# A change to a kernel

A Trainium2 kernel in raw Bass. Each change is traced through the code before it is run; then its result is given, and at the end why.

## The inputs

From the reference program:

~~~python
D_MODEL = 1024
BATCH = 1
SEQ = 512
DEPTH = 1
PLE_DIM = 256
NSA_HEADS = 8
NSA_GROUPS = 2
NSA_HPG = NSA_HEADS // NSA_GROUPS
HEAD_DIM = 64
CMP_LEN = 32
CMP_STRIDE = 16
CMP_HIDDEN = 256
SEL_LEN = 64
SEL_TOP = 16
WINDOW = 512
Q_BLOCK = 128
FORCE_SCORE = 1e4
CONV_CH = 512
CONV_WIDTH = 31
D_FF = 2816
FFN_CONV_WIDTH = 3
EPS = 1e-6
NEG = -1e30
NSA_Q = NSA_HEADS * HEAD_DIM
NSA_KV = 3 * 2 * NSA_GROUPS * HEAD_DIM
NSA_GATE = 3 * NSA_HEADS
CONV_IN = 2 * CONV_CH
MERGE = 2 * D_MODEL
N_IN = NSA_Q + NSA_KV + NSA_GATE + CONV_IN + MERGE
IN_SPLITS = (NSA_Q, NSA_Q + NSA_KV, NSA_Q + NSA_KV + NSA_GATE, NSA_Q + NSA_KV + NSA_GATE + CONV_IN)
DEPTH_2 = 2
N_MIXERS = 2
N_HEADS = 16
HEAD_DIM_2 = D_MODEL // N_HEADS
CONV_WIDTH_2 = 3
D_FF_2 = 4 * D_MODEL
N_ATTN = (DEPTH_2 + 1) // 2
N_CONV = DEPTH_2 // 2
RMS_EPS = 1e-6
NEG_INF = -1e30
_drawn_inputs = setup_inputs
def setup_inputs(seed=0):
    out = dict(first_inputs(seed))
    for name, value in second_inputs(seed + 1).items():
        if name != "x":
            out[name + "_2"] = value
    return out
def setup_inputs(seed=0):
    import zlib
    import numpy as np
    out = dict(_drawn_inputs(seed))
    spreads = {}
    factors = {'cmp_pos_k': 64.0,
     'cmp_pos_v': 8.0,
     'conv_b': 2.876,
     'conv_ln_b': 5.488,
     'b_conv_out': 3.117,
     'ffn_conv_b': 2.696,
     'g_ple': 5.619}
    for name, (base, spread) in spreads.items():
        noise = np.random.default_rng([zlib.crc32(name.encode()), seed]).standard_normal(out[name].shape)
        drawn = base * np.exp(spread * noise) if base else spread * noise
        out[name] = __import__('jax').numpy.asarray(drawn.astype(out[name].dtype))
    for name, factor in factors.items():
        out[name] = (out[name] * factor).astype(out[name].dtype)
    return out
~~~

## The kernel

This version passes the check below. Parts that the changes do not touch are left out, as marked.

~~~python
import math
from contextlib import ExitStack
import numpy as np
import concourse.bass as bass
from concourse import mybir
P = 128
S = 512
D = 1024
DC = D // P
HD = 64
NEG = -1e30
EPS = 1e-6
RAW = 3
RING = 3
ROT = 7
NB = 7
UW = 1024
CONV_TAPS = 31
PAD = CONV_TAPS - 1
CT = 4
NC1 = 31
NCP = 32
# ... lines 23 to 28 stand in the diff
F32 = mybir.dt.float32
F32R = mybir.dt.float32r
# ... lines 31 to 34 left out
def layout_units():
    u, at = 0, {}
    def stage(name, n):
# ... lines 38 to 51 stand in the diff
    for kind, p in ffn_order(len(FF1_PARTS)):
        stage(f"ffn_{kind}{p}", 2 * FF1_PARTS[p] if kind == "up" else 8)
    stage("ple0", 10)
    stage("forget", 1)
    stage("fox", 24)
    stage("fox_out", 8)
    for kind, p in ffn_order(len(FF2_PARTS)):
        stage(f"mlp1_{kind}{p}", 8)
    stage("ple1", 10)
    stage("conv3", 24)
    stage("conv3_out", 8)
    for kind, p in ffn_order(len(FF2_PARTS)):
        stage(f"mlp2_{kind}{p}", 8)
# ... lines 65 to 70 stand in the diff
    U = layout_units()
    return U["pairs"] + 5 * (p - 1) if p else U["q0"]
def ffn_order(parts):
    order = [("up", 0)]
    for p in range(1, parts):
        order += [("up", p), ("down", p - 1)]
# ... lines 77 to 93 stand in the diff
        if u not in embeds:
            bank[u] = at % ROT
# ... lines 96 to 98 left out
        bank[u] = u % 2
# ... lines 100 to 104 left out
    before, holder = {}, {}
    for u in sorted(bank):
# ... lines 107 to 112 stand in the diff
FOX_AHEAD = 16
# ... lines 114 to 120 left out
    for u0 in sorted(groups):
# ... lines 122 to 132 left out
NVEC = _n
def build(nc, x_in, p_in, weights, vectors, out):
    U = layout_units()
    GROUPS = group_sizes()
    BANK, BANK_BEFORE = bank_table()
    SLOT_DONE = slot_table(GROUPS)
    with ExitStack() as ctx:
        def sb(name, shape, dt=F32, scope=ctx):
            tile = scope.enter_context(nc.sbuf_tensor(name, shape, dt))
            rest = -(-(-math.prod(shape[1:]) // 8) * 8) % LINE
            if rest:
                scope.enter_context(nc.sbuf_tensor(name + "_rest", [P, rest], F32))
            return tile
        def sem(name):
            return ctx.enter_context(nc.semaphore(name))
        w_raw = sb("w_raw", [P, RAW, UW])
        w_hi = sb("w_hi", [P, RING, UW], F32R)
        w_lo = sb("w_lo", [P, RING, UW], F32R)
        X = sb("resid", [P, DC, S])
        xg_hi = sb("xg_hi", [P, DC, S], F32R)
        xg_lo = sb("xg_lo", [P, DC, S], F32R)
        R = sb("inv_rms", [P, 1, S])
        with ExitStack() as sel:
            prob_s = sb("prob_s", [P, 2, 1280], scope=sel)
        sq = sb("sq", [P, 2, S])
        sq_sum = sb("sq_sum", [P, 1, S])
        T = sb("tile_a", [P, 2, S])
        T2 = sb("tile_b", [P, 2, S])
        vec = sb("vec", [P, NVEC])
        ident = sb("ident", [P, P])
# ... lines 163 to 166 left out
        ones = sb("ones", [P, P])
# ... lines 168 to 170 left out
        eps_col = sb("eps_col", [P, 1])
        rms_c = sb("rms_c", [P, 2, QB])
        token = sb("token", [P, 14])
        head_sel = sb("head_sel", [P, 8])
        m1 = ExitStack()
        conv_acc = sb("conv_acc", [P, CT, S], scope=m1)
        with ExitStack() as early:
            sb("before_glu", [P, S], scope=early)
            glu = sb("glu", [P, CT, PAD + S], scope=early)
# ... lines 180 to 182 left out
        with ExitStack() as early:
            cmask = sb("cmask", [P, QB, NCP], scope=early)
            own = sb("own", [2 * NC1, P], scope=early)
            causal = sb("causal", [P, P], scope=early)
            hid = sb("hid", [2 * NC1, 2, 2 * P], scope=early)
            hid_hi = sb("hid_hi", [P, 2, 2, 2 * NC1], F32R, early)
            hid_lo = sb("hid_lo", [P, 2, 2, 2 * NC1], F32R, early)
# ... lines 190 to 196 stand in the diff
            kk_lo = sb("kk_lo", [P, 2, S], F32R, att)
            vv_hi = sb("vv_hi", [P, 2, 2, QB, P], F32R, att)
            vv_lo = sb("vv_lo", [P, 2, 2, QB, P], F32R, att)
            kc_f = sb("kc_f", [P, NCP], scope=att)
            kc_hi = sb("kc_hi", [P, NCP], F32R, att)
            kc_lo = sb("kc_lo", [P, NCP], F32R, att)
            vc_f = sb("vc_f", [2 * NC1, P], scope=att)
            vc_hi = sb("vc_hi", [2 * NC1, P], F32R, att)
            vc_lo = sb("vc_lo", [2 * NC1, P], F32R, att)
            gates = sb("gates", [P, QB, 32], scope=att)
            q_hi = sb("q_hi", [P, 2, S], F32R, att)
            q_lo = sb("q_lo", [P, 2, S], F32R, att)
            prob_c = sb("prob_c", [P, 2, QB, 2, NC1], scope=att)
# ... lines 210 to 215 stand in the diff
        y_hi = sb("y_hi", [P, DC, S], F32R, m1)
# ... lines 217 to 251 left out
        ps = ctx.enter_context(nc.psum_tensor("ps", [P, 8, S], F32))
        w_loaded = [sem(f"w_loaded{s}") for s in range(RAW)]
        w_hi_ready = sem("w_hi_ready")
        w_ready = sem("w_ready")
        unit_done = sem("unit_done")
# ... lines 257 to 263 stand in the diff
            sem(f"norm_{n}") for n in ("ssq", "rms", "inverse", "broadcast", "r"))
        prep_hi, prep_lo = sem("prep_hi"), sem("prep_lo")
        post_t, post_x = sem("post_t"), sem("post_x")
        final_x = sem("final_x")
        def stage_sems(stage, *names):
            return {n: sem(f"{stage}_{n}") for n in names}
        s_glu = stage_sems("glu", "t", "sig", "pad")
        s_cmp = stage_sems("cmp", "dup", "blk", "hi", "lo", "gelu", "turned", "ghi", "glo", "out", "khi", "klo")
        s_kv = stage_sems("kv", "hi", "lo", "turned", "zero")
        s_gate = stage_sems("gate", "sig", "turned", "ready")
        s_mrg = stage_sems("merge", "sig", "conv")
# ... lines 275 to 280 left out
        s_fg = stage_sems("forget", "dve", "act")
# ... lines 282 to 285 left out
        def vcol(name, i, n=1):
            return vec[:, ds(i + VEC[name], n)]
# ... lines 288 to 293 left out
        def _(sp):
            def load(u):
                slot = u % RAW
                if u >= RAW:
                    sp.wait_ge(w_ready, u - RAW + 1)
# ... lines 299 to 312 stand in the diff
                sp.dma_start(out[:, m:m + 1, :], X[:, m:m + 1, :]).then_inc(out_stored, 16)
            sp.wait_ge(out_stored, 16 * DC)
        @block.gpsimd
        def _(pool):
            pool.memset(ident[:], 0.0).then_inc(c_pool, 1)
# ... lines 318 to 341 left out
            def low(u):
                slot = u % RING
                pool.wait_ge(w_hi_ready, u + 1)
                pool.tensor_tensor(w_lo[:, slot, :], w_raw[:, u % RAW, :], w_hi[:, slot, :].bitcast(F32),
                                   ALU.subtract).then_inc(w_ready, 1)
            def add_squares(n, m0, m1):
                for m in range(m0, m1):
                    pool.wait_ge(squared, DC * (n - 1) + m + 1)
# ... lines 350 to 356 stand in the diff
                    low(u)
# ... lines 358 to 372 left out
        def _(pe):
            def three(o, w, x, wl, xl, start, stop):
                pe.matmul(o, w, x, start=start, stop=False)
                pe.matmul(o, w, xl, start=False, stop=False)
                return pe.matmul(o, wl, x, start=False, stop=stop)
            def wblock(u, k):
                return w_hi[:, u % RING, k * P:(k + 1) * P], w_lo[:, u % RING, k * P:(k + 1) * P]
            def weights_here(u):
                pe.wait_ge(w_ready, u + 1)
# ... lines 382 to 395 left out
            def unit(u, xh=xg_hi, xl=xg_lo, n=DC, ready=None):
                part(u, 0, n, xh, xl, n, ready)
            def group(u0, k0, k1, xh=xg_hi, xl=xg_lo, ready=None, tiles=None):
                size = GROUPS[u0]
                for k in range(k0, k1):
                    if ready is not None:
# ... lines 402 to 408 stand in the diff
                        wh, wl = wblock(u, pos)
                        mm = three(ps[:, BANK[u0 + t], :], wh, xh[:, k, :], wl, xl[:, k, :], k == 0, k == DC - 1)
                        if k == DC - 1:
                            mm.then_inc(unit_done, 1)
# ... lines 413 to 427 left out
            def group_and_norm(u0, n, ready):
                size = GROUPS[u0]
                group(u0, 0, DC - 1, ready=ready)
                group(u0, DC - 1, DC, ready=ready, tiles=(0, size - 3))
# ... lines 432 to 469 stand in the diff
            for half in range(2):
                wh, wl = wblock(uu, half)
                three(ps[:, 4, 0:2 * NC1], wh, hid_hi[:, 0, half, :], wl, hid_lo[:, 0, half, :], half == 0, half == 1)
            for half in range(2):
                cols = slice(2 * P + half * P, 2 * P + (half + 1) * P)
# ... lines 475 to 491 stand in the diff
                n = (qi + 1) * P
                qs = slice(qi * P, n)
# ... lines 494 to 558 left out
            def values(b, kb):
# ... lines 560 to 566 stand in the diff
            for j in range(9):
                b = j - 1
                for i in range(QB):
# ... lines 570 to 575 left out
                    elif i == 0:
                        pe.wait_ge(s_ln["sum"], 3)
                        pe.wait_ge(A1["exps"], 64)
# ... lines 579 to 584 stand in the diff
                        elif b:
                            values(b - 1, QB - 1)
# ... lines 587 to 807 left out
        def _(dve):
            def scaled(u, out, done=bank_free):
                dve.wait_ge(unit_done, u + 1)
                dve.tensor_tensor(out, ps[:, BANK[u]:BANK[u] + 1, :], R[:], ALU.mult).then_inc(done, 1)
            def bank(u):
                return ps[:, BANK[u]:BANK[u] + 1, :]
            def low(out, x, hi, done):
                dve.tensor_tensor(out, x, hi.bitcast(F32), ALU.subtract).then_inc(done, 1)
# ... lines 816 to 833 left out
            for n, key in enumerate(("exps", "lo", "olo", "probs")):
                dve.memset(token[:, n + 1:n + 2], 0.0).then_inc(A2[key], CREDIT)
            dve.memset(token[:, 9:10], 0.0).then_inc(s_mrg["sig"], CREDIT)
            dve.wait_ge(c_dve, 1)
            for t in (vv_hi, vv_lo):
                for hd in range(2):
                    other = t[:, hd, :, :, (1 - hd) * HD:(2 - hd) * HD].rearrange("p a b c -> p (a b) c")
# ... lines 841 to 847 stand in the diff
                    add_square(1, m)
# ... lines 849 to 891 stand in the diff
                        o = blk[:, kv, 8 * half:8 * half + 8, g * NC1:(g + 1) * NC1]
# ... lines 893 to 935 stand in the diff
            def query_low(p):
# ... lines 937 to 953 stand in the diff
            def normalise(A, e, i, par, st, pr, qi, gate=None):
# ... lines 955 to 967 left out
            def head_normalise(A, s, qi, st, probs, gate=None):
# ... lines 969 to 971 left out
                for hd in range(2):
                    row = probs[:, hd, P_OFF[qi]:P_OFF[qi] + (qi + 1) * P]
                    dve.tensor_scalar(row, row, st[:, 2, hd, qi:qi + 1], None if gate is None else gate(hd), ALU.mult,
                                      ALU.bypass if gate is None else ALU.mult).then_inc(A["probs"], 1)
# ... lines 976 to 982 stand in the diff
                    query_low(counted[1])
# ... lines 984 to 1025 left out
            def ln_add(ct):
                dve.wait_ge(s_mrg["conv"], (ct + 1) * CONV_TAPS)
                if ct > 1:
                    dve.wait_ge(s_ln["sum"], ct - 1)
                x = conv_acc[:, 0, :] if ct == 1 else ln_sum[:]
                dve.tensor_tensor(ln_sum[:], x, conv_acc[:, ct, :], ALU.add).then_inc(s_ln["sum"], 1)
            def ln_squares(ct):
                dve.wait_ge(s_ln["sq"], ct + 1)
                if ct == 0:
                    dve.tensor_copy(T[:, 1, :], sq[:, 0, :]).then_inc(s_ln["acc"], 1)
                else:
                    dve.wait_ge(s_ln["acc"], ct)
                    dve.tensor_tensor(T[:, 1, :], T[:, 1, :], sq[:, ct % 2, :], ALU.add).then_inc(s_ln["acc"], 1)
            acc4 = [conv_acc[:, ct, :] for ct in range(CT)]
# ... lines 1040 to 1055 stand in the diff
                        head_normalise(A1, QB * j + i, i, stat, (prob_s, prob_w)[br],
                                       lambda hd: gates[:, i, 8 * (1 + br) + 4 * hd + p:8 * (1 + br) + 4 * hd + p + 1])
                    if b >= 0:
                        if i == 0 and b % 2:
                            cmp_low(b // 2)
# ... lines 1061 to 1068 stand in the diff
                            dve.tensor_tensor(acc4[ct], acc4[ct], ps[:, 2, :], ALU.subtract).then_inc(s_ln["cent"], 1)
                    elif j == 8 and i < 3:
# ... lines 1071 to 1157 left out
                def add(m):
                    if m:
                        add_square(norm_n + 1, m)
# ... lines 1161 to 1294 left out
                def add(m):
                    dve.wait_ge(post_t, DC * k + m + 1)
                    dve.tensor_tensor(X[:, m:m + 1, :], X[:, m:m + 1, :], after[m % 2], ALU.add).then_inc(post_x, 1)
# ... lines 1298 to 1364 left out
        def _(act):
            def copy_hi(out, x, done, scale=1.0):
                act.activation(out, x, ACT.Copy, scale=scale).then_inc(done, 1)
            split = [0]
            def highs(n):
                for u in range(split[0], min(n, U["end"])):
                    if u >= RING:
                        name, count = SLOT_DONE[u - RING]
                        act.wait_ge(group_used if name == "group_used" else unit_done, count)
                    act.wait_ge(w_loaded[u % RAW], 16 * (u // RAW + 1))
                    act.activation(w_hi[:, u % RING, :], w_raw[:, u % RAW, :], ACT.Copy).then_inc(w_hi_ready, 1)
                split[0] = max(split[0], min(n, U["end"]))
            def bank(u):
                return ps[:, BANK[u]:BANK[u] + 1, :]
            def taken(u):
                act.wait_ge(bank_free, u + 1)
            def square_in_bank(n, x, m):
                if m > 1:
                    act.wait_ge(summed, (DC - 1) * (n - 1) + m - 1)
                act.activation(sq_sum[:] if m == 0 else ps[:, NB:NB + 1, :], x, ACT.Square).then_inc(squared, 1)
            def square(n, m):
                if m > 2:
                    act.wait_ge(summed, (DC - 1) * (n - 1) + m - 2)
                act.activation(sq_sum[:] if m == 0 else sq[:, m % 2:m % 2 + 1, :], X[:, m:m + 1, :], ACT.Square).then_inc(squared, 1)
            def prep_high(m, g):
                act.activation(xg_hi[:, m:m + 1, :], X[:, m:m + 1, :], ACT.Copy, scale=g).then_inc(prep_hi, 1)
            def norm_root(n):
                act.wait_ge(ssq_done, n)
                act.activation(rms_c[:, 0, :], ps[:, NB, 0:QB], ACT.Sqrt, bias=eps_col[:]).then_inc(rms_done, 1)
# ... lines 1394 to 1462 stand in the diff
                               bias=st[:, 0, par, qi:qi + 1], accum_out=st[:, 1, par, qi:qi + 1]).then_inc(A["exps"], 1)
            def turned_hi(A, e, b, pt, kb):
                act.wait_ge(A["turned"], e + 1)
# ... lines 1466 to 1496 left out
                act.activation(tiles, tiles, ACT.Sigmoid).then_inc(s_mrg["sig"], 1)
# ... lines 1498 to 1743 left out
def _pack(w, rows=None, cols=None):
    w = w if cols is None else w[:, cols]
    k, n = w.shape
    return w.reshape(k // P, P, n // P, P).transpose(2, 1, 0, 3).reshape(n // P, P, k)
def _full(t):
    return np.concatenate([t, np.zeros((*t.shape[:-1], UW - t.shape[-1]), t.dtype)], -1) if t.shape[-1] < UW else t
def _weights(a):
    U = layout_units()
    f = np.float32
    w_in = a["w_in"][0]
    kv0 = 4 * P
    gates0, conv0 = kv0 + 768, kv0 + 768 + 24
    merge0 = conv0 + 1024
    out = []
    def add(stage, t):
        assert len(out) == U[stage], stage
# ... lines 1760 to 1781 stand in the diff
    up, down = a["w_up"][0], a["w_down"][0]
# ... lines 1783 to 1805 left out
    for u0, n in group_sizes().items():
# ... lines 1807 to 1844 left out
~~~

## The check

Each version is built for the chip and then run in the instruction-level simulator with its race detector on. The run must end, and the outputs must be finite and agree with the reference within bounds. A version can fail by a data race, a semaphore race, a deadlock, NaN or inf, wrong values, a read of memory that it has not written, or a refusal by the build. The simulator fills memory that was never written with NaN and refuses most reads of bytes that still belong to an earlier tile.

## Change 1, to the kernel above

~~~diff
--- before.py
+++ after.py
@@ -23,6 +23,7 @@
 FF1_PARTS = (8, 8, 6)
 FF2_PARTS = (8, 8, 8, 8)
 QB = S // P
+X_PARTS = ((0, 1), (1, 2), (2, 4), (4, 6), (6, 8))
 P_OFF = (0, 128, 384, 768)
 CREDIT = 2
 LINE = 64
@@ -38,14 +39,13 @@
         nonlocal u
         at[name] = u
         u += n
-    stage("glu", 8)
     stage("cmp_in", 4)
-    stage("cmp_hidden", 8)
-    stage("keys", 2)
+    stage("glu", 4)
+    stage("hidden_k", 8)
+    stage("hidden_v", 8)
+    stage("q0", 1)
     stage("cmp_out", 1)
-    stage("values", 2)
     stage("gates", 1)
-    stage("q0", 1)
     stage("pairs", 19)
     stage("mix", 8)
     stage("w_out", 8)
@@ -65,6 +65,13 @@
     stage("ple2", 10)
     at["end"] = u
     return at
+def glu_unit(t):
+    U = layout_units()
+    return U["glu"] + t if t < 4 else U["hidden_k"] + 2 * (t - 4) + 1
+def hidden_unit(kv, i):
+    return layout_units()[("hidden_k", "hidden_v")[kv]] + 2 * i
+def kv_unit(n):
+    return layout_units()["hidden_v"] + 2 * n + 1
 def merge_unit(m):
     return layout_units()["pairs"] + m + min(m // 4 + 1, 3)
 def query_unit(p):
@@ -77,17 +84,21 @@
     return order + [("down", parts - 1)]
 def group_sizes():
     U = layout_units()
-    sizes = {"glu": 5, "w_out": 2, "ffn_up0": 4, "forget": 4, "fox_out": 2, "mlp1_up0": 5, "conv3": 5, "conv3_out": 3,
+    sizes = {"cmp_in": 5, "w_out": 2, "ffn_up0": 4, "forget": 4, "fox_out": 2, "mlp1_up0": 5, "conv3": 5, "conv3_out": 3,
              "mlp2_up0": 5}
     return {**{U[stage]: n for stage, n in sizes.items()}, U["ple1"] + 2: 5, U["ple2"] + 2: 5}
 def bank_table():
     U = layout_units()
     bank = {}
-    for u in range(U["glu"], U["cmp_hidden"]):
-        bank[u] = (u - U["glu"]) % ROT
-    for u in range(U["keys"], U["w_out"]):
-        if u != U["cmp_out"]:
-            bank[u] = u % 2
+    for i in range(4):
+        bank[U["cmp_in"] + i] = i
+    for t in range(8):
+        bank[glu_unit(t)] = (4, 5, 6, 0, 1, 2, 3, 0)[t]
+    for n in range(4):
+        bank[kv_unit(n)] = (1, 2, 3, 0)[n]
+    bank[U["q0"]], bank[U["gates"]] = 2, 0
+    for u in range(U["pairs"], U["w_out"]):
+        bank[u] = u % 2
     embeds = {U[f"ple{n}"] + i for n in range(3) for i in range(2)}
     at = 0
     for u in range(U["w_out"], U["forget"]):
@@ -107,6 +118,9 @@
         before[u] = holder.get(bank[u])
         holder[bank[u]] = u
     return bank, before
+EARLY_TAPS = 62
+EARLY_IDLE = 8
+LN_ADD = ((0, 1), (4, 0), (7, 3))
 NSA_FILL = [((2, 2),) * 4] + [((2, 2),) * 4, ((2, 2, 2), (2, 1), (2, 2), (2, 1))] * 4
 def nsa_made(j, i):
     return sum(sum(map(sum, phase)) for phase in NSA_FILL[:j]) + sum(map(sum, NSA_FILL[j][:i + 1]))
@@ -190,7 +204,6 @@
             kv_dup = sb("kv_dup", [P, 4, S], scope=early)
             blk = sb("blk", [P, 2, 16, 2 * NC1], scope=early)
             blk_hi = sb("blk_hi", [P, 2, 16, 2 * NC1], F32R, early)
-            blk_lo = sb("blk_lo", [P, 2, 16, 2 * NC1], F32R, early)
         merge = sb("merge", [P, 16, S], scope=m1)
         with ExitStack() as att:
             kk_hi = sb("kk_hi", [P, 2, S], F32R, att)
@@ -210,6 +223,8 @@
             c_stat = sb("c_stat", [P, 4, 2, QB], scope=att)
             prob_w = sb("prob_w", [P, 2, 1280], scope=att)
             stat = sb("stat", [P, 3, 2, QB], scope=att)
+            with ExitStack() as early:
+                blk_lo = sb("blk_lo", [P, 2, 16, 2 * NC1], F32R, early)
             pt_hi = sb("pt_hi", [P, 2, S], F32R, att)
             pt_lo = sb("pt_lo", [P, 2, S], F32R, att)
             ln_sum = sb("ln_sum", [P, S], scope=att)
@@ -257,7 +272,9 @@
         group_used = sem("group_used")
         bank_free = sem("bank_free")
         vec_loaded, p_loaded, out_stored = (sem(n) for n in ("vec_loaded", "p_loaded", "out_stored"))
-        x_loaded = [sem(f"x_loaded{c}") for c in range(DC // 2)]
+        x_loaded = [sem(f"x_loaded{c}") for c in range(len(X_PARTS))]
+        first_loaded, first_hi, first_ready = sem("first_loaded"), sem("first_hi"), sem("first_ready")
+        gain_loaded = sem("gain_loaded")
         c_pool, c_dve, c_act = sem("const_pool"), sem("const_dve"), sem("const_act")
         squared, summed = sem("squared"), sem("summed")
         ssq_done, rms_done, inv_done, bcast_done, r_done = (
@@ -299,14 +316,17 @@
                 sp.dma_start(w_raw[:, slot:slot + 1, :].rearrange("p a n -> p (a n)"),
                              weights[ds(u, 1)].rearrange("a p n -> (a p) n")).then_inc(w_loaded[slot], 16)
             def load_x(c):
-                sp.dma_start(X[:, 2 * c:2 * c + 2, :], x_in[:, 2 * c:2 * c + 2, :]).then_inc(x_loaded[c], 16)
+                a, b = X_PARTS[c]
+                sp.dma_start(X[:, a:b, :], x_in[:, a:b, :]).then_inc(x_loaded[c], 16)
             load_x(0)
-            sp.dma_start(vec[:], vectors).then_inc(vec_loaded, 16)
-            load(0)
+            sp.dma_start(w_raw[:, 0, UW // 2:UW], weights[0, :, UW // 2:UW]).then_inc(w_loaded[0], 16)
             load_x(1)
+            load(1)
             load_x(2)
             load_x(3)
-            for u in range(1, U["end"]):
+            load_x(4)
+            sp.dma_start(vec[:, DC:NVEC], vectors[:, DC:NVEC]).then_inc(vec_loaded, 16)
+            for u in range(2, U["end"]):
                 load(u)
             for m in range(DC):
                 sp.wait_ge(post_x, 5 * DC + m + 1)
@@ -350,7 +370,12 @@
                     if m > 1:
                         pool.wait_ge(summed, (DC - 1) * (n - 1) + m - 1)
                     pool.tensor_tensor(sq_sum[:], sq_sum[:], sq[:, m % 2:m % 2 + 1, :], ALU.add).then_inc(summed, 1)
-            u = 0
+            for half in range(2):
+                cols = slice(half * UW // 2, (half + 1) * UW // 2)
+                pool.wait_ge(first_hi if half == 0 else w_hi_ready, 1)
+                pool.tensor_tensor(w_lo[:, 0, cols], w_raw[:, 0, cols], w_hi[:, 0, cols].bitcast(F32),
+                                   ALU.subtract).then_inc(first_ready if half == 0 else w_ready, 1)
+            u = 1
             for n, u0, embed in ((5, U["forget"], False), (7, U["mlp1_up0"], False), (9, U["ple1"] + 2, True),
                                  (11, U["conv3"], False), (13, U["mlp2_up0"], False), (15, U["ple2"] + 2, True)):
                 while u < u0 + (2 if embed else 3):
@@ -402,7 +427,9 @@
                         ready(k)
                     for t in range(*(tiles or (0, size))):
                         u, pos = u0 + (k * size + t) // DC, (k * size + t) % DC
-                        if pos == 0:
+                        if u == 0 and pos == 0:
+                            pe.wait_ge(first_ready, 1)
+                        elif pos == (DC // 2 if u == 0 else 0):
                             weights_here(u)
                         if k == 0:
                             bank_here(u0 + t)
@@ -432,38 +459,56 @@
                 norm_sums(n)
                 group(u0, DC - 1, DC, tiles=(size - 3, size))
                 norm_spread(n)
+            pe.wait_ge(c_dve, 4)
+            for _ in range(EARLY_IDLE):
+                pe.matmul(ps[:, 0, 0:P], ones[:], ones[:], start=True, stop=True)
             pe.wait_ge(c_pool, 16)
-            pe.wait_ge(c_dve, 4)
-            u0 = U["glu"]
+            u0 = U["cmp_in"]
             group(u0, 0, 5, ready=prepared(0))
             norm_sums(1)
             group(u0, 5, 7, ready=prepared(0))
             norm_spread(1)
             group(u0, 7, DC, ready=prepared(0))
-            for u in range(u0 + GROUPS[u0], U["cmp_hidden"]):
-                unit(u)
+            def hidden(kv, i):
+                uu = hidden_unit(kv, i)
+                if i == 0:
+                    pe.wait_ge(s_cmp["lo"], kv + 1)
+                weights_here(uu)
+                for c in range(4):
+                    o = ps[0:2 * NC1, 4 + kv, 0:2 * P]
+                    xh, xl = blk_hi[:, kv, 4 * i + c, :], blk_lo[:, kv, 4 * i + c, :]
+                    wh, wl = (w[:, uu % RING, c * 2 * P:(c + 1) * 2 * P] for w in (w_hi, w_lo))
+                    mm = three(o, xh, wh, xl, wl, i == 0 and c == 0, i == 3 and c == 3)
+                mm.then_inc(unit_done, 1)
             def hidden_turn(kv):
                 pe.wait_ge(s_cmp["gelu"], kv + 1)
+                if kv:
+                    pe.wait_ge(s_cmp["glo"], 1)
                 for half in range(2):
-                    mm = pe.transpose(ps[:, 6 + kv, half * 64:half * 64 + 2 * NC1], hid[:, kv, half * P:(half + 1) * P],
+                    mm = pe.transpose(ps[:, 6, kv * P + half * 64:kv * P + half * 64 + 2 * NC1], hid[:, kv, half * P:(half + 1) * P],
                                       ident[0:2 * NC1, 0:2 * NC1])
                 mm.then_inc(s_cmp["turned"], 1)
-            for kv in range(2):
-                pe.wait_ge(s_cmp["lo"], kv + 1)
-                for i in range(4):
-                    uu = U["cmp_hidden"] + 4 * kv + i
-                    weights_here(uu)
-                    for c in range(4):
-                        o = ps[0:2 * NC1, 2 + kv, 0:2 * P]
-                        xh, xl = blk_hi[:, kv, 4 * i + c, :], blk_lo[:, kv, 4 * i + c, :]
-                        wh, wl = (w[:, uu % RING, c * 2 * P:(c + 1) * 2 * P] for w in (w_hi, w_lo))
-                        mm = three(o, xh, wh, xl, wl, i == 0 and c == 0, i == 3 and c == 3)
-                    mm.then_inc(unit_done, 1)
-                    if kv == 1 and i == 1:
-                        hidden_turn(0)
-            unit(U["keys"])
+            def values_turn(j):
+                pe.wait_ge(bank_free, kv_unit(2 + j) + 1)
+                if j:
+                    pe.wait_ge(s_kv["lo"], 4)
+                for tb in range(QB):
+                    mm = pe.transpose(ps[:, 3, tb * P:(tb + 1) * P], T2[:, j, tb * P:(tb + 1) * P], ident[:])
+                mm.then_inc(s_kv["turned"], 1)
+            for t in range(1, 4):
+                unit(glu_unit(t))
+            for i in range(4):
+                hidden(0, i)
+                unit(glu_unit(4 + i))
+            for n in range(4):
+                hidden(1, n)
+                unit(kv_unit(n))
+                if n == 0:
+                    hidden_turn(0)
             hidden_turn(1)
-            unit(U["keys"] + 1)
+            values_turn(0)
+            unit(U["q0"])
+            values_turn(1)
             uu = U["cmp_out"]
             weights_here(uu)
             pe.wait_ge(s_cmp["glo"], 2)
@@ -475,17 +520,12 @@
                 mm = three(ps[0:2 * NC1, 5, 0:P], hid_hi[:, 1, half, :], w_hi[:, uu % RING, cols], hid_lo[:, 1, half, :],
                            w_lo[:, uu % RING, cols], half == 0, half == 1)
             mm.then_inc(unit_done, 1)
-            for u in range(U["values"], U["q0"] + 1):
-                unit(u)
-            for j in range(2):
-                pe.wait_ge(bank_free, U["values"] + j + 1)
+            unit(U["gates"])
+            def gates_turn():
+                pe.wait_ge(s_gate["sig"], 1)
                 for tb in range(QB):
-                    mm = pe.transpose(ps[:, 6 - j, tb * P:(tb + 1) * P], T2[:, j, tb * P:(tb + 1) * P], ident[:])
-                mm.then_inc(s_kv["turned"], 1)
-            pe.wait_ge(s_gate["sig"], 1)
-            for tb in range(QB):
-                mm = pe.transpose(ps[:, 4, tb * 32:(tb + 1) * 32], sq[0:32, 0, tb * P:(tb + 1) * P], ident[0:32, 0:32])
-            mm.then_inc(s_gate["turned"], 1)
+                    mm = pe.transpose(ps[:, 4, tb * 32:(tb + 1) * 32], ln_sum[0:32, tb * P:(tb + 1) * P], ident[0:32, 0:32])
+                mm.then_inc(s_gate["turned"], 1)
             def head_scores(A, s, qi, terms):
                 if s:
                     pe.wait_ge(A["exps"], 2 * s)
@@ -560,7 +600,7 @@
                 if b % 2 == 0 and kb == 0 and b:
                     pe.wait_ge(A1["olo"], b // 2)
                 head_values(A1, event(b) + kb, kb, vv_hi[:, :, b % 2], vv_lo[:, :, b % 2], b % 2 == 0 and kb == 0, b % 2 == 1 and kb == QB - 1)
-            pe.wait_ge(c_act, 4)
+            pe.wait_ge(c_act, 5)
             pe.wait_ge(s_kv["lo"], 6)
             pe.wait_ge(s_kv["zero"], 4)
             pe.wait_ge(s_cmp["klo"], 2)
@@ -579,6 +619,8 @@
                         pe.matmul(ps[:, 2, :], mean_ch[:], ln_sum[:], start=True, stop=True).then_inc(s_ln["mean"], 1)
                     if j or i:
                         fill(pieces[0])
+                    else:
+                        gates_turn()
                     if b >= 0:
                         if i:
                             values(b, i - 1)
@@ -841,7 +883,7 @@
                     dve.tensor_scalar(other, ones[:, 0:HD].unsqueeze(1).to_broadcast([P, 2 * QB, HD]), 0.0, None,
                                       ALU.mult).then_inc(s_kv["zero"], 1)
             dve.memset(glu[:, :, 0:PAD], 0.0).then_inc(s_glu["pad"], 1)
-            dve.wait_ge(vec_loaded, 16)
+            dve.wait_ge(gain_loaded, 16)
             dve.wait_ge(c_pool, 16)
             for m in range(DC):
                 if m:
@@ -849,43 +891,29 @@
                 prep_low(0, m, vcol("g_mix", m))
             norm_inverse(1)
             dve.wait_ge(r_done, copies(1))
-            def taps(n0, n1):
-                for n in range(n0, n1):
+            dve.wait_ge(vec_loaded, 16)
+            tapped = [0]
+            def taps(count):
+                for n in range(tapped[0], tapped[0] + count):
                     ct, k = divmod(n, CONV_TAPS)
-                    acc, src, w = conv_acc[:, ct, :], glu[:, ct, k:k + S], vcol("conv_w", n)
-                    if ct == CT - 1:
-                        acc = ps[:, NB, :]
+                    acc, src, w = ps[:, NB, :], glu[:, ct, k:k + S], vcol("conv_w", n)
                     if k == 0:
+                        if n:
+                            dve.wait_ge(s_mrg["conv"], n)
                         ins = dve.tensor_scalar(acc, src, w, vcol("conv_b", ct), ALU.mult, ALU.add)
                     else:
                         dve.wait_ge(s_mrg["conv"], n)
                         ins = dve.scalar_tensor_tensor(acc if k < CONV_TAPS - 1 else conv_acc[:, ct, :], src, w, acc, ALU.mult, ALU.add)
                     ins.then_inc(s_mrg["conv"], 1)
-            u0 = U["glu"]
-            dve.wait_ge(s_glu["pad"], 1)
-            for i in range(CT):
-                u = u0 + 2 * i
+                tapped[0] += count
+            def glu_tile(i):
+                u, v = glu_unit(2 * i), glu_unit(2 * i + 1)
                 scaled(u, T[:, i % 2:i % 2 + 1, :], s_glu["t"])
-                scaled(u + 1, bank(u + 1), s_glu["t"])
+                scaled(v, bank(v), s_glu["t"])
                 dve.wait_ge(s_glu["t"], 2 * i + 2)
                 dve.wait_ge(s_glu["sig"], i + 1)
-                dve.tensor_tensor(glu[:, i:i + 1, PAD:PAD + S], T[:, i % 2:i % 2 + 1, :], bank(u + 1), ALU.mult).then_inc(bank_free, 2)
-                if i:
-                    dve.wait_ge(bank_free, u0 + 2 * i)
-                    taps(9 * (i - 1), 9 * i)
-            dve.wait_ge(bank_free, u0 + 2 * CT)
-            for j in range(4):
-                uu = U["cmp_in"] + j
-                dve.wait_ge(unit_done, uu + 1)
-                dve.tensor_tensor(kv_dup[0:HD, j, :], ps[0:HD, BANK[uu], :], R[0:HD, 0, :], ALU.mult).then_inc(s_cmp["dup"], 1)
-                dve.tensor_tensor(kv_dup[HD:P, j, 0:S - 1], ps[HD:P, BANK[uu], 1:S], R[HD:P, 0, 1:S], ALU.mult).then_inc(bank_free, 1)
-                if j < 3:
-                    taps(27 + 4 * j, 31 + 4 * j)
-            dve.memset(kc_f[:], 0.0).then_inc(s_cmp["out"], 1)
-            dve.memset(token[:, 12:13], 0.0).then_inc(bank_free, 8)
-            dve.wait_ge(s_cmp["dup"], 4)
-            dve.wait_ge(bank_free, U["keys"])
-            for kv, pos in enumerate(("pos_k", "pos_v")):
+                dve.tensor_tensor(glu[:, i:i + 1, PAD:PAD + S], T[:, i % 2:i % 2 + 1, :], bank(v), ALU.mult).then_inc(bank_free, 2 if i < 2 else 4)
+            def blocks(kv, pos):
                 for g in range(2):
                     src = kv_dup[:, 2 * kv + g, :].rearrange("p (c s) -> p s c", s=16)
                     for half in range(2):
@@ -893,43 +921,60 @@
                         at = VEC[pos] + 8 * half
                         dve.tensor_tensor(o, src[:, 0:16:2, half:half + NC1],
                                           vec[:, at:at + 8].unsqueeze(2).to_broadcast([P, 8, NC1]), ALU.add).then_inc(s_cmp["blk"], 1)
-            for kv in range(2):
+            def block_low(kv):
                 dve.wait_ge(s_cmp["hi"], kv + 1)
                 low(blk_lo[:, kv], blk[:, kv], blk_hi[:, kv], s_cmp["lo"])
             def hidden_low(kv):
                 dve.wait_ge(s_cmp["ghi"], kv + 1)
-                low(hid_lo[:, kv], ps[:, 6 + kv, 0:P].rearrange("p (a b) -> p a b", b=64)[:, :, 0:2 * NC1], hid_hi[:, kv],
+                low(hid_lo[:, kv], ps[:, 6, kv * P:(kv + 1) * P].rearrange("p (a b) -> p a b", b=64)[:, :, 0:2 * NC1], hid_hi[:, kv],
                     s_cmp["glo"])
+            def kv_scaled(n, out):
+                dve.wait_ge(unit_done, kv_unit(n) + 1)
+                dve.tensor_tensor(out, bank(kv_unit(n)), R[:], ALU.mult).then_inc(bank_free, 2)
             def keys(j):
-                uu = U["keys"] + j
-                scaled(uu, T[:, j:j + 1, :])
+                kv_scaled(j, T[:, j:j + 1, :])
                 dve.wait_ge(s_kv["hi"], j + 1)
                 low(kk_lo[:, j, :], T[:, j, :], kk_hi[:, j, :], s_kv["lo"])
-            taps(39, 62)
+            def values_low(j):
+                dve.wait_ge(s_kv["hi"], 4 + 2 * j)
+                for hd in range(2):
+                    cols = slice(hd * HD, (hd + 1) * HD)
+                    low(vv_lo[:, hd, j, :, cols], ps[:, 3, :].rearrange("p (a b) -> p a b", b=P)[:, :, cols],
+                        vv_hi[:, hd, j, :, cols], s_kv["lo"])
+            dve.wait_ge(s_glu["pad"], 1)
+            for j in range(4):
+                uu = U["cmp_in"] + j
+                dve.wait_ge(unit_done, uu + 1)
+                dve.tensor_tensor(kv_dup[0:HD, j, :], ps[0:HD, BANK[uu], :], R[0:HD, 0, :], ALU.mult).then_inc(s_cmp["dup"], 1)
+                dve.tensor_tensor(kv_dup[HD:P, j, 0:S - 1], ps[HD:P, BANK[uu], 1:S], R[HD:P, 0, 1:S], ALU.mult).then_inc(bank_free, 1)
+            dve.memset(kc_f[:], 0.0).then_inc(s_cmp["out"], 1)
+            dve.wait_ge(s_cmp["dup"], 4)
+            dve.wait_ge(bank_free, U["cmp_in"] + 4)
+            blocks(0, "pos_k")
+            glu_tile(0)
+            blocks(1, "pos_v")
+            block_low(0)
+            dve.wait_ge(bank_free, glu_unit(1) + 1)
+            taps(2)
+            block_low(1)
+            glu_tile(1)
+            taps(14)
+            glu_tile(2)
+            taps(14)
+            dve.wait_ge(bank_free, glu_unit(5) + 1)
+            glu_tile(3)
+            taps(4)
+            keys(0)
             hidden_low(0)
-            taps(62, 78)
-            keys(0)
+            taps(6)
+            keys(1)
+            taps(8)
+            dve.wait_ge(bank_free, kv_unit(1) + 1)
+            kv_scaled(2, T2[:, 0:1, :])
+            taps(8)
+            kv_scaled(3, T2[:, 1:2, :])
             hidden_low(1)
-            taps(78, 83)
-            keys(1)
-            dve.memset(token[:, 13:14], 0.0).then_inc(bank_free, 1)
-            dve.wait_ge(unit_done, U["cmp_out"] + 1)
-            dve.wait_ge(s_cmp["out"], 1)
-            dve.tensor_copy(kc_f[0:HD, 0:NC1], ps[0:HD, 4, 0:NC1]).then_inc(s_cmp["out"], 1)
-            dve.tensor_copy(kc_f[HD:P, 0:NC1], ps[HD:P, 4, NC1:2 * NC1]).then_inc(s_cmp["out"], 1)
-            dve.tensor_tensor(vc_f[:], ps[0:2 * NC1, 5, 0:P], own[:], ALU.mult).then_inc(s_cmp["out"], 1)
-            dve.wait_ge(s_cmp["khi"], 2)
-            dve.wait_ge(s_cmp["out"], 4)
-            low(kc_lo[:], kc_f[:], kc_hi[:], s_cmp["klo"])
-            low(vc_lo[:], vc_f[:], vc_hi[:], s_cmp["klo"])
-            taps(83, 87)
-            for j in range(2):
-                uu = U["values"] + j
-                scaled(uu, T2[:, j:j + 1, :])
-                taps(87 + 4 * j, 91 + 4 * j)
-            uu = U["gates"]
-            dve.wait_ge(s_kv["lo"], 2)
-            scaled(uu, T[:, 0:1, :])
+            taps(EARLY_TAPS - 56)
             def query_scaled(p):
                 u = query_unit(p)
                 scaled(u, bank(u), A1["q"])
@@ -937,17 +982,22 @@
                 dve.wait_ge(A1["qhi"], p + 1)
                 dve.scalar_tensor_tensor(q_lo[:, p % 2:p % 2 + 1, :], bank(query_unit(p)), HD ** -0.5,
                                          q_hi[:, p % 2:p % 2 + 1, :].bitcast(F32), ALU.mult, ALU.subtract).then_inc(bank_free, 1)
+            values_low(0)
             query_scaled(0)
             query_low(0)
-            for j in range(2):
-                dve.wait_ge(s_kv["hi"], 4 + 2 * j)
-                for hd in range(2):
-                    cols = slice(hd * HD, (hd + 1) * HD)
-                    low(vv_lo[:, hd, j, :, cols], ps[:, 6 - j, :].rearrange("p (a b) -> p a b", b=P)[:, :, cols],
-                        vv_hi[:, hd, j, :, cols], s_kv["lo"])
-            dve.wait_ge(s_gate["turned"], 1)
-            dve.tensor_copy(gates[:], ps[:, 4, 0:QB * 32].rearrange("p (a b) -> p a b", b=32)).then_inc(s_gate["ready"], 1)
-            dve.wait_ge(s_kv["lo"], 6)
+            values_low(1)
+            dve.wait_ge(unit_done, U["cmp_out"] + 1)
+            dve.wait_ge(s_cmp["out"], 1)
+            dve.tensor_copy(kc_f[0:HD, 0:NC1], ps[0:HD, 4, 0:NC1]).then_inc(s_cmp["out"], 1)
+            dve.tensor_copy(kc_f[HD:P, 0:NC1], ps[HD:P, 4, NC1:2 * NC1]).then_inc(s_cmp["out"], 1)
+            dve.tensor_tensor(vc_f[:], ps[0:2 * NC1, 5, 0:P], own[:], ALU.mult).then_inc(s_cmp["out"], 1)
+            dve.memset(token[:, 12:13], 0.0).then_inc(bank_free, 1)
+            dve.wait_ge(s_cmp["khi"], 2)
+            dve.wait_ge(s_cmp["out"], 4)
+            low(kc_lo[:], kc_f[:], kc_hi[:], s_cmp["klo"])
+            low(vc_lo[:], vc_f[:], vc_hi[:], s_cmp["klo"])
+            dve.wait_ge(s_kv["lo"], 2)
+            scaled(U["gates"], T[:, 0:1, :])
             def peak(A, e, par, st, qi, b):
                 dve.wait_ge(A["scores"], e + 1)
                 dve.tensor_reduce(st[:, 0, par, qi:qi + 1], ps[:, b, 0:(qi + 1) * P], AX.X, ALU.max, negate=True).then_inc(A["peak"], 1)
@@ -976,7 +1026,6 @@
             def head_low(A, y, kb):
                 dve.wait_ge(A["hi"], y + 1)
                 low(pt_lo[:, :, kb * P:S], ps[:, 4:6, kb * P:S], pt_hi[:, :, kb * P:S], A["lo"])
-            dve.wait_ge(s_gate["ready"], 1)
             counted = [0, None]
             def nsa_evict(n):
                 if counted[1] is not None:
@@ -1040,16 +1089,17 @@
             for j in range(9):
                 p, br, b = j // 2, j % 2, j - 1
                 for i in range(QB):
-                    tap = 95 + QB * j + i
                     if j < 8:
                         if j == 0 and i == 0:
                             cmp_peak(0)
                         head_peaks(A1, QB * j + i, i, stat)
+                        if j == 0 and i == 0:
+                            dve.wait_ge(s_gate["turned"], 1)
+                            dve.tensor_copy(gates[:], ps[:, 4, 0:QB * 32].rearrange("p (a b) -> p a b", b=32)).then_inc(s_gate["ready"], 1)
+                            dve.wait_ge(s_gate["ready"], 1)
                     nsa_evict(nsa_made(j, i - 1) if i else nsa_made(j - 1, QB - 1) if j else 0)
-                    if tap < CT * CONV_TAPS:
-                        taps(tap, tap + 1)
-                    elif tap < CT * CONV_TAPS + 3:
-                        ln_add(tap - CT * CONV_TAPS + 1)
+                    if tapped[0] < CT * CONV_TAPS:
+                        taps(1)
                     if i == 1 and br == 0 and j < 8:
                         cmp_normalise(p)
                     if j < 8:
@@ -1061,8 +1111,12 @@
                         elif i == 0 and b:
                             out_low(b // 2 - 1)
                         head_low(A1, event(b) + i, i)
+                    if tapped[0] < CT * CONV_TAPS:
+                        taps(1)
                     if br and i == QB - 1 and j < 7:
                         cmp_peak(p + 1)
+                    if (j, i) in LN_ADD:
+                        ln_add(LN_ADD.index((j, i)) + 1)
                     if j == 8 and i == 0:
                         dve.wait_ge(s_ln["mean"], 1)
                         for ct in range(CT):
@@ -1394,69 +1448,94 @@
             def norm_copy(n):
                 act.wait_ge(bcast_done, n)
                 act.activation(R[:, 0, :], ps[:, NB, :], ACT.Copy).then_inc(r_done, 1)
+            act.dma_start(vec[:, 0:DC], vectors[:, 0:DC]).then_inc(gain_loaded, 16)
+            act.dma_start(w_raw[:, 0, 0:UW // 2], weights[0, :, 0:UW // 2]).then_inc(first_loaded, 16)
+            act.wait_ge(c_dve, 4)
+            act.activation(token[:, 13:14], eps_col[:], ACT.Copy).then_inc(c_act, 1)
+            act.wait_ge(gain_loaded, 16)
+            for m in range(DC):
+                act.wait_ge(x_loaded[[a <= m < b for a, b in X_PARTS].index(True)], 16)
+                prep_high(m, vcol("g_mix", m))
+                if m == 0:
+                    for half in range(2):
+                        cols = slice(half * UW // 2, (half + 1) * UW // 2)
+                        act.wait_ge(first_loaded if half == 0 else w_loaded[0], 16)
+                        act.activation(w_hi[:, 0, cols], w_raw[:, 0, cols], ACT.Copy).then_inc(first_hi if half == 0 else w_hi_ready, 1)
+                    split[0] = 1
+                square_in_bank(1, X[:, m:m + 1, :], m)
+                if m in (1, 4):
+                    highs(m // 3 + 2)
             act.wait_ge(vec_loaded, 16)
-            act.wait_ge(c_dve, 4)
-            for m in range(DC):
-                act.wait_ge(x_loaded[m // 2], 16)
-                prep_high(m, vcol("g_mix", m))
-                square_in_bank(1, X[:, m:m + 1, :], m)
-                if m in (1, 4, 7):
-                    highs(m // 3 + 1)
             act.wait_ge(c_pool, 16)
+            highs(4)
             act.activation(ident_r[:], ident[:], ACT.Copy).then_inc(c_act, 1)
             act.activation(causal_r[:], causal[:], ACT.Copy).then_inc(c_act, 1)
             act.activation(cmp_mask_r[:], cmask[:], ACT.Copy).then_inc(c_act, 1)
             act.activation(ones_r[:], ones[:], ACT.Copy).then_inc(c_act, 1)
-            highs(4)
+            highs(5)
             norm_root(1)
-            highs(5)
+            highs(7)
             norm_copy(1)
-            u0 = U["glu"]
-            for i, ahead in enumerate((8, 9, 9, 11)):
-                highs(u0 + ahead)
+            def glu_sigmoid(i):
+                tile = bank(glu_unit(2 * i + 1))
                 act.wait_ge(s_glu["t"], 2 * i + 2)
-                act.activation(bank(u0 + 2 * i + 1), bank(u0 + 2 * i + 1), ACT.Sigmoid).then_inc(s_glu["sig"], 1)
-            highs(U["cmp_hidden"] + RING)
-            for kv in range(2):
+                act.activation(tile, tile, ACT.Sigmoid).then_inc(s_glu["sig"], 1)
+            def block_high(kv):
                 act.wait_ge(s_cmp["blk"], 4 * (kv + 1))
                 copy_hi(blk_hi[:, kv], blk[:, kv], s_cmp["hi"])
             def hidden_gelu(kv):
-                act.activation(hid[:, kv, :], ps[0:2 * NC1, 2 + kv, 0:2 * P], ACT.Gelu_apprx_tanh).then_inc(s_cmp["gelu"], 1)
+                act.wait_ge(unit_done, hidden_unit(kv, 3) + 1)
+                act.activation(hid[:, kv, :], ps[0:2 * NC1, 4 + kv, 0:2 * P], ACT.Gelu_apprx_tanh).then_inc(s_cmp["gelu"], 1)
             def hidden_high(kv):
                 act.wait_ge(s_cmp["turned"], kv + 1)
-                copy_hi(hid_hi[:, kv], ps[:, 6 + kv, 0:P].rearrange("p (a b) -> p a b", b=64)[:, :, 0:2 * NC1], s_cmp["ghi"])
+                copy_hi(hid_hi[:, kv], ps[:, 6, kv * P:(kv + 1) * P].rearrange("p (a b) -> p a b", b=64)[:, :, 0:2 * NC1], s_cmp["ghi"])
             def keys(j):
-                highs(U["keys"] + j + 1 + RING)
-                taken(U["keys"] + j)
+                taken(kv_unit(j))
                 copy_hi(kk_hi[:, j, :], T[:, j, :], s_kv["hi"])
-            highs(U["cmp_hidden"] + 4 + RING)
+            def values_high(j):
+                act.wait_ge(s_kv["turned"], j + 1)
+                for hd in range(2):
+                    cols = slice(hd * HD, (hd + 1) * HD)
+                    copy_hi(vv_hi[:, hd, j, :, cols], ps[:, 3, :].rearrange("p (a b) -> p a b", b=P)[:, :, cols], s_kv["hi"])
+            highs(glu_unit(0) + 1 + RING)
+            highs(glu_unit(1) + 1 + RING)
+            block_high(0)
+            glu_sigmoid(0)
+            highs(glu_unit(2) + 1 + RING)
+            block_high(1)
+            highs(glu_unit(3) + 1 + RING)
+            glu_sigmoid(1)
+            highs(glu_unit(5) + 1 + RING)
+            glu_sigmoid(2)
+            highs(hidden_unit(0, 3) + 1 + RING)
             hidden_gelu(0)
-            highs(U["cmp_hidden"] + 6 + RING)
+            highs(glu_unit(7) + 1 + RING)
+            glu_sigmoid(3)
+            highs(kv_unit(0) + 1 + RING)
+            keys(0)
             hidden_high(0)
-            highs(U["cmp_hidden"] + 8 + RING)
+            highs(kv_unit(1) + 1 + RING)
+            keys(1)
+            highs(kv_unit(2) + 1 + RING)
+            highs(hidden_unit(1, 3) + 1 + RING)
             hidden_gelu(1)
-            keys(0)
+            highs(kv_unit(3) + 1 + RING)
             hidden_high(1)
-            keys(1)
-            highs(U["cmp_out"] + 1 + RING)
-            act.wait_ge(s_cmp["out"], 4)
-            copy_hi(kc_hi[:], kc_f[:], s_cmp["khi"])
-            copy_hi(vc_hi[:], vc_f[:], s_cmp["khi"])
-            highs(U["values"] + 2 + RING)
-            highs(U["gates"] + 1 + RING)
-            taken(U["gates"])
-            act.activation(sq[:, 0, :], T[:, 0, :], ACT.Sigmoid).then_inc(s_gate["sig"], 1)
+            values_high(0)
             def query_high(p):
                 u = query_unit(p)
                 highs(u + 1 + RING)
                 act.wait_ge(A1["q"], p + 1)
                 copy_hi(q_hi[:, p % 2:p % 2 + 1, :], bank(u), A1["qhi"], HD ** -0.5)
             query_high(0)
-            for j in range(2):
-                act.wait_ge(s_kv["turned"], j + 1)
-                for hd in range(2):
-                    cols = slice(hd * HD, (hd + 1) * HD)
-                    copy_hi(vv_hi[:, hd, j, :, cols], ps[:, 6 - j, :].rearrange("p (a b) -> p a b", b=P)[:, :, cols], s_kv["hi"])
+            values_high(1)
+            highs(U["cmp_out"] + 1 + RING)
+            act.wait_ge(s_cmp["out"], 4)
+            copy_hi(kc_hi[:], kc_f[:], s_cmp["khi"])
+            copy_hi(vc_hi[:], vc_f[:], s_cmp["khi"])
+            highs(U["gates"] + 1 + RING)
+            taken(U["gates"])
+            act.activation(ln_sum[:], T[:, 0, :], ACT.Sigmoid).then_inc(s_gate["sig"], 1)
             def exps(A, e, par, st, pr, qi, b):
                 act.wait_ge(A["peak"], e + 1)
                 act.activation(pr[:, P_OFF[qi]:P_OFF[qi] + (qi + 1) * P], ps[:, b, 0:(qi + 1) * P], ACT.Exp,
@@ -1760,22 +1839,21 @@
         out.extend(_full(t))
     def inter(*ts):
         return np.stack(ts, 1).reshape(-1, *ts[0].shape[1:])
-    add("glu", inter(_pack(w_in[:, conv0:conv0 + 512]), _pack(w_in[:, conv0 + 512:conv0 + 1024])))
+    glu = inter(_pack(w_in[:, conv0:conv0 + 512]), _pack(w_in[:, conv0 + 512:conv0 + 1024]))
     dup = [w_in[:, kv0 + i * P + g * HD:kv0 + i * P + (g + 1) * HD] for i in range(2) for g in range(2)]
     add("cmp_in", np.concatenate([_pack(np.concatenate([d, d], 1)) for d in dup]))
+    add("glu", glu[:4])
     hidden = [a[n][0].reshape(4, 4, P, 256).transpose(0, 2, 1, 3).reshape(4, P, UW) for n in ("w_cmp_k1", "w_cmp_v1")]
-    add("cmp_hidden", np.concatenate(hidden))
-    kv = lambda i: w_in[:, kv0 + i * P:kv0 + (i + 1) * P]
-    add("keys", np.concatenate([_pack(kv(2)), _pack(kv(4))]))
+    add("hidden_k", inter(hidden[0], glu[4:]))
+    add("hidden_v", inter(hidden[1], np.concatenate([_pack(w_in[:, kv0 + i * P:kv0 + (i + 1) * P]) for i in (2, 4, 3, 5)])))
+    heads = np.concatenate([np.arange(g * 256 + p * HD, g * 256 + (p + 1) * HD) for p in range(4) for g in range(2)])
+    q, merge = _pack(w_in[:, heads]), _pack(w_in[:, merge0:])
+    add("q0", q[:1])
     k2, v2 = a["w_cmp_k2"][0], a["w_cmp_v2"][0]
     add("cmp_out", np.concatenate([_pack(np.concatenate([k2, k2], 1)), np.tile(v2.reshape(2, P, 1, HD), (1, 1, 2, 1)).transpose(1, 0, 2, 3).reshape(1, P, 2 * P)], -1))
-    add("values", np.concatenate([_pack(kv(3)), _pack(kv(5))]))
     gate = np.zeros((D, P), f)
     gate[:, :24] = w_in[:, gates0:gates0 + 24]
     add("gates", _pack(gate))
-    heads = np.concatenate([np.arange(g * 256 + p * HD, g * 256 + (p + 1) * HD) for p in range(4) for g in range(2)])
-    q, merge = _pack(w_in[:, heads]), _pack(w_in[:, merge0:])
-    add("q0", q[:1])
     add("pairs", np.concatenate([np.stack([*q[p + 1:p + 2], *merge[4 * p:4 * p + 4]]) for p in range(4)]))
     add("mix", np.concatenate([_pack(a["w_o_nsa"][0][heads]), _pack(a["w_conv_out"][0])], -1))
     add("w_out", _pack(a["w_out"][0]))
~~~

### Trace

**Step 1. Hunks in order.**
- `X_PARTS`: X loads become five parts.
- Stages: cmp_in 0–3, glu 4–7, hidden_k 8–15, hidden_v 16–23, q0 24, cmp_out 25, gates 26, pairs 27. `glu_unit`, `hidden_unit` and `kv_unit` index the interleave.
- `group_sizes` and `bank_table`: the first group moves to cmp_in; explicit banks.
- `EARLY_TAPS`, `LN_ADD`: convolution schedule.
- `blk_lo` moves under `pt_hi`/`pt_lo`.
- New semaphores: a fifth `x_loaded`, `first_*`, `gain_loaded`.
- SP/Pool/PE: unit 0 travels in two halves; `vec` is split.
- PE: idle matmuls, `hidden`, turns into banks 6 and 3, `gates_turn` from `ln_sum`, `c_act` 5.
- DVE: all taps in bank 7, new order, `bank_free` steps of 2 and 4.
- ACT: matching order. `_weights`: matching packing.

**Step 2. Unit numbering and packing.** The old total before pairs was 8+4+8+2+1+2+1+1 = 27; the new one is 4+4+8+8+1+1+1 = 27, so later parities stand. `inter(hidden[0], glu[4:])` puts hidden on 8,10,12,14 and glu on 9,11,13,15, as `hidden_unit` and `glu_unit` say. Columns (2,4,3,5) give two keys and then two values on 17,19,21,23. PE issues group 0–4, then 5–7, hidden/glu 8–15, hidden/kv 16–23, 24, 25, 26, so `unit_done` rises in unit order.

**Step 3. Does `bank_free` keep meaning "u+1"?** DVE: cmp_in gives 4; `glu_tile` gives 6, 8, 12, 16; `kv_scaled` gives 18, 20, 22, 24; `query_low(0)` 25; the token memset 26; gates 27. Unit 9 or 11 freed means at least 12, and `taken(kv_unit(0))` is 18. Every value agrees.

**Step 4. Banks.** Unit 7 (bank 0) follows unit 0; 9, 11, 13 follow 1, 2, 3; 15 (bank 0) follows 7 and needs 8; 17 follows 9; 19 follows 11; 21 follows 13; 23 follows 15; 24 (bank 2) follows 19; 26 follows 23. `before` in `bank_table` yields these holders; the body of `bank_here` is left out.

Hidden(0) writes bank 4 without `bank_here`. It waits for `s_cmp["lo"]` 1, from `block_low(0)`, which follows `glu_tile(0)`; that tile's bank 4 read completed at `dve.wait_ge(s_glu["t"], 2 * i + 2)`. Hidden(1) in bank 5 waits for lo 2, after `dve.wait_ge(bank_free, glu_unit(1) + 1)`, so the bank 5 product is finished too.

Bank 6: `hidden_turn(0)` waits for gelu 1. ACT reaches that after `glu_sigmoid(1)`, which saw t at 4, so unit 6 was read. `hidden_turn(1)` waits for glo 1, the end of DVE's reads, which themselves followed ACT's ghi. The Trainium skill's PSUM page makes a bank × quadrant collision possible at any address, and here each pair has a semaphore between.

Bank 3: `values_turn(0)` waits for 22, after unit 21 was read. `values_turn(1)` waits for lo 4 = two keys plus two `values_low(0)` ops. ACT and DVE readers are split by `s_kv["hi"]` 4 and 6.

Cmp_out writes banks 4 and 5 after glo 2, hence after both gelu reads.

**Step 5. Bank 7 taps.** `dve.wait_ge(r_done, copies(1))` follows ACT's copy of R out of the bank. A new channel tile at n=31 writes the bank after `dve.wait_ge(s_mrg["conv"], n)`, which covers the read by tap 30. Early counts: 2+14+14+4+6+8+8+6 = 62. Tap 31 reads `glu[:, 1]`; the wait for 12 ahead of `glu_tile(3)` covers its 8. Tap 93 reads `glu[:, 3]`; the wait for 20 covers 16.
In the loop two taps a slot finish the remaining 62 by slot 30, (7,2). `ln_add(1)` needs 62, and has it; `ln_add(2)` at (4,0) needs 93 and has 62+34 = 96; `ln_add(3)` at (7,3) needs 124 and has it. Old taps 93 on also used bank 7, through slot 28; other uses around slots 29–30 are not printed.

**Step 6. Unit 0 in halves.** ACT loads columns 0–511, SP 512–1023. Pool's half 0 waits for `first_hi`, half 1 for `w_hi_ready`. PE waits for `first_ready` at pos 0 and for `w_ready` at pos 4, which is k=0, t=4. Could `load(3)` overwrite w_raw slot 0 while Pool still reads half 0? It waits for `w_ready` 1, from the half 1 op. A Q7 core starts N+1 only after its share of N, by the Trainium skill's GPSIMD page, so completion of the second covers the first. ACT sets `split[0] = 1`, so unit 0 is not copied twice. Slot 0's later wait is 32: 16 from SP plus 16 from `load(3)`.

**Step 7. First constants.** DVE waits for `gain_loaded`, then `vec_loaded` before conv and position columns. `VEC` is not printed; the split needs g_mix in columns 0–7, and naming it "gain" fits that. `c_act` has five increments: token, ident_r, causal_r, cmp_mask_r, ones_r, and PE waits for 5. `token[:, 13]` now belongs to ACT alone, the DVE memset being gone.

**Step 8. Overlays.** `blk_lo` is 2·16·62·4 = 7936 bytes; `pt_hi` plus `pt_lo` are 8192, so `ln_sum` is untouched. PE's last `blk_lo` read is unit 22, and ACT passes `unit_done` 23 in `hidden_gelu(1)` before any pt write. The early tiles now total 29696 bytes, under merge's 32768, so `kk_hi` no longer shares bytes with them and may be written while blocks live.
`prob_s` (10240) covers `sq`, `sq_sum` and `T`. Gates moved from `sq` to `ln_sum`, so exps may write `prob_s` before the turn. `T[:, 0]` is read by the sigmoid, whose sig 1 PE waits for before the turn; exps first reach those bytes in slot (0,1), behind a peak that DVE gives after its wait for `s_gate["turned"]`.
`ln_sum`: ACT writes, PE turns it after sig 1, and DVE waits for `s_gate["turned"]` in slot (0,0) before `ln_add(1)` writes in (0,1).

**Step 9. T reuse.** `glu_tile(2)` rewrites `T[:, 0]` after the wait for 6. `keys(1)` rewrites `T[:, 1]`, last read by `glu_tile(3)`: the earlier `keys(0)` waited for hi 1, which ACT gave after 18. Gates rewrite `T[:, 0]` after lo 2.

**Step 10. Is there a cycle?** ACT `highs(n + 1 + RING)` demands unit n done. `highs(15)` needs units 8–11: hidden(0,0) needs lo 1, given after `block_high(0)`, already issued. `highs(19)` needs unit 15, which needs `bank_free` 8 from `glu_tile(1)`, whose sigmoid is issued. `highs(21)` needs 17, before `hidden_turn(0)` on PE. `highs(25)` needs 21, which needs 14 from `glu_tile(3)`, whose sigmoid is issued. `values_high(0)` needs 22, and DVE reaches that without ACT beyond `hidden_high(0)` and `keys(1)`. `values_turn(1)` needs lo 4, after `values_high(0)`. `highs(28)` needs 24; `highs(29)` needs 25, after glo 2; gates need 24. Each is satisfied.

At (0,0) DVE waits for the gates turn after its peaks. PE issues `gates_turn()` there, needing only sig 1, sent before ACT's exps. PE's later bank 4 writes depend on probabilities normalised after the gates copy.

**Step 11. Weighing.** No printed line yields a race, cycle or stale read. The riskiest new access is `ln_sum` carrying the gates, closed by `dve.wait_ge(s_gate["turned"], 1)`; next are the bank 4 and 5 hidden writes, closed by `s_cmp["lo"]`. Residual doubt lies in unseen lines: the `VEC` order, bank 7 late in the attention loop, and the semaphore total. The forecast is a pass.

Verdict before the run: it passes the check (chance of passing: 83 in 100).

### Result

The version passed the check. It also gave the right result on a Trainium2 chip.

## Why change 1 passed

A near version failed with a data race:

~~~text
RaceCondition: Single-core race (core 0)
WRITE(prob_s) without proper synchronization with prior op READ(sq) which is PE instruction #609, but this WRITE is only synchronized with PE instructions through #608.
Prior Instruction I-2323 :  PE Matmult wait:S[gate_sig]>=1 out=[dt.float32@ps_set+2048:[[4096, 128], [1, 32]]] in=[dt.float32@ident_set:[[128, 32], [1, 32]], dt.float32@sq_set:[[1024, 32], [1, 128]]] start_tensor_calc=True stop_tensor_calc=True is_transpose=True tile_size=(32, 128) tile_position=(0, 0) 
[cut]
~~~

From that version to this one:

~~~diff
--- before.py
+++ after.py
@@ -525,5 +525,5 @@
                 pe.wait_ge(s_gate["sig"], 1)
                 for tb in range(QB):
-                    mm = pe.transpose(ps[:, 4, tb * 32:(tb + 1) * 32], sq[0:32, 0, tb * P:(tb + 1) * P], ident[0:32, 0:32])
+                    mm = pe.transpose(ps[:, 4, tb * 32:(tb + 1) * 32], ln_sum[0:32, tb * P:(tb + 1) * P], ident[0:32, 0:32])
                 mm.then_inc(s_gate["turned"], 1)
             def head_scores(A, s, qi, terms):
@@ -1536,5 +1536,5 @@
             highs(U["gates"] + 1 + RING)
             taken(U["gates"])
-            act.activation(sq[:, 0, :], T[:, 0, :], ACT.Sigmoid).then_inc(s_gate["sig"], 1)
+            act.activation(ln_sum[:], T[:, 0, :], ACT.Sigmoid).then_inc(s_gate["sig"], 1)
             def exps(A, e, par, st, pr, qi, b):
                 act.wait_ge(A["peak"], e + 1)
~~~

The easiest place to break is the gate sigmoid's scratch tile. `prob_s` sits in the scope that closes before `sq`, `sq_sum` and `T` are allocated: 2·1280·4 = 10240 bytes against 4096 + 2048 + 4096, so those tiles share its bytes.

The change moves the gate transposes into `gates_turn()`, issued in the first attention slot behind the scores. ACT's `head_exps` waits only for `A["peak"]`, which rests on those scores and not on the turn.

The near version kept the sigmoid in `sq[:, 0, :]`. Its message names PE #609, a transpose reading `sq`, and a `WRITE(prob_s)` ordered only through #608. The output at element 2048 (bank 4) and the input at `sq`'s start make #609 the `tb` = 0 transpose. The writer's instruction is cut; likely it is slot 0's `head_exps`, whose first 128 columns are those bytes.

Here the sigmoid goes to `ln_sum`, outside that overlap. The next printed writer, `ln_add(1)` at (0, 1), runs on DVE after `dve.wait_ge(s_gate["turned"], 1)` in (0, 0), and `mm.then_inc(s_gate["turned"], 1)` sits on the last transpose. `blk_lo` takes 7936 of the 8192 bytes of `pt_hi` and `pt_lo`, so it stays off `ln_sum`.

The deciding rule comes from the message: a write must be synchronized with the earlier read of the same bytes.

The trace in hindsight. The forecast was right. Step 8 decided it: it added `prob_s` to 10240 bytes, noted that `exps` may write it before the turn, and closed `ln_sum` with the wait on `s_gate["turned"]` ahead of `ln_add(1)`. The near version's race confirms the first half.

The counts of 62 early taps, 96 at (4, 0), 29696 early bytes and the `bank_free` values recount the same.

Step 4 leaned on the unprinted `bank_here`, Step 5 on unprinted uses of bank 7, and Step 7 guessed the `VEC` order from the name "gain". The pass settles these for the tested run, along with the semaphore total.

To carry over. When a transpose is moved later on PE's queue, check whether its source tile shares bytes with a tile that another engine may by then write, and name the wait that orders that write after the read.
